# A change to a kernel

A Trainium2 kernel in raw Bass. Each change is traced through the code before it is run; then its result is given, and at the end why.

## The inputs

From the reference program:

~~~python
D_MODEL = 1024
BATCH = 1
SEQ = 256
DEPTH = 2
CHUNK = 64
N_META = 16
Q_BLOCK = 128
PAD = Q_BLOCK - N_META
N_A_LAYERS = DEPTH // 2
N_B_LAYERS = DEPTH - N_A_LAYERS
RMS_EPS = 1e-6
GN_EPS = 1e-5
ROPE_THETA = 10000.0
MASK_VALUE = -1e30
RET_HEADS = 4
RET_QK_DIM = D_MODEL // RET_HEADS
RET_V_DIM = 2 * D_MODEL // RET_HEADS
RET_IN = 2 * RET_HEADS * RET_QK_DIM + 2 * RET_HEADS * RET_V_DIM
MLA_HEADS = 8
MLA_NOPE = 128
MLA_ROPE = 64
MLA_V = 128
MLA_Q_RANK = 768
MLA_KV_RANK = 512
FFN_HIDDEN = ((8 * D_MODEL + 3 * 256 - 1) // (3 * 256)) * 256
DEPTH_2 = 1
H_A = 8
HD_A = 64
W_A = H_A * HD_A
MOBA_BLOCK = 256
MOBA_TOPK = 3
Q_CHUNK = 64
NUM_BUCKETS = 32
MAX_EXACT = NUM_BUCKETS // 2
MAX_DISTANCE = 128
H_B = 4
HD_B = 128
W_B = H_B * HD_B
CONV_K = 4
DN_CHUNK = 64
N_GROUPS = 4
EXPERTS_PER_GROUP = 8
TOPK_IN_GROUP = 2
D_FF_EXPERT = 256
D_IN = 3 * W_A + 4 * W_B + 2 * H_B + 2 * D_MODEL
N_MOD = 6
EPS = 1e-6
NEG = -1e30
_drawn_inputs = setup_inputs
def setup_inputs(seed=0):
    out = dict(first_inputs(seed))
    for name, value in second_inputs(seed + 1).items():
        if name != "x":
            out[name + "_2"] = value
    return out
def setup_inputs(seed=0):
    import zlib
    import numpy as np
    out = dict(_drawn_inputs(seed))
    spreads = {}
    factors = {'norm_mix_g': 3.749,
     'norm_ffn_g': 4.391,
     'ret_gn_g': 8.0,
     'mla_norm_kv_g': 8.0,
     'mla_kv_a_norm_g': 8.0,
     'mla_q_a_norm_g': 8.0,
     'rel_bias_2': 3.152,
     'final_norm_w_2': 7.78,
     'norm1_w_2': 8.0,
     'norm2_w_2': 4.781,
     'b_mod_2': 3.458,
     'onorm_w_2': 8.0,
     'b_rg_2': 8.0,
     'b_re_2': 23.304}
    for name, (base, spread) in spreads.items():
        noise = np.random.default_rng([zlib.crc32(name.encode()), seed]).standard_normal(out[name].shape)
        drawn = base * np.exp(spread * noise) if base else spread * noise
        out[name] = jnp.asarray(drawn.astype(out[name].dtype))
    for name, factor in factors.items():
        out[name] = (out[name] * factor).astype(out[name].dtype)
    return out
~~~

## The kernel

This version passes the check below. Parts that the changes do not touch are left out, as marked.

~~~python
import numpy as np
import concourse.bass as bass
from concourse import mybir
from concourse.alu_op_type import AluOpType as ALU
from contextlib import ExitStack
F32 = mybir.dt.float32
F32R = mybir.dt.float32r
I32 = mybir.dt.int32
ACT = mybir.ActivationFunctionType
AX = mybir.AxisListType
D = 1024
KD = 8
NMETA = 16
NX = 256
# ... lines 15 to 81 left out
    at, out = 0, {}
# ... lines 83 to 101 left out
NDEC = 656
# ... lines 103 to 106 left out
class Queue:
    def __init__(self, sem):
        self.sem, self.count, self.items, self.seen, self.clock = sem, 0, [], {}, 0.0
# ... lines 110 to 117 left out
    def wait_one(self, sem, n):
        self.clock = max(self.clock, WHEN.get((sem.name, n), 0.0) + 0.08)
        if self.seen.get(sem.name, 0) < n:
            self.seen[sem.name] = n
            self.items.append(lambda e: e.wait_ge(sem, n))
    def do(self, make, *after, cost=0.15):
        self.wait(*after)
        self.count += 1
        self.clock += cost
        WHEN[self.sem.name, self.count] = self.clock + 0.06
        self.items.append(lambda e: make(e).then_inc(self.sem, 1))
        return self.sem, self.count
# ... lines 130 to 147 left out
class Ring:
    busy = [0.0]
    def __init__(self, queue, sems):
        self.queue, self.sems, self.n = queue, sems, [0] * len(sems)
    def load(self, slot, out, in_, *after):
        self.n[slot] += 16
        sem, n = self.sems[slot], self.n[slot]
        self.queue.silent(lambda e: e.dma_start(out, in_).then_inc(sem, 16), *after)
        self.busy[0] = max(self.busy[0], self.queue.clock + 1.0) + width(out) * out.shape[0] * 4 / 360e3
        WHEN[sem.name, n] = self.busy[0] + 1.5
        return sem, n
# ... lines 159 to 162 left out
class Program:
    def __init__(self, nc, ctx, io):
        self.nc, self.ctx, self.io = nc, ctx, io
        self.sem = lambda name: ctx.enter_context(nc.semaphore(name))
        self.pe, self.act, self.dve, self.pool, self.sp = (Queue(self.sem(f"s_{n}")) for n in
                                                          ("pe", "act", "dve", "pool", "sp"))
        self.bank = [ctx.enter_context(nc.psum_tensor(f"bank{i}", [128, 512], F32)) for i in range(8)]
# ... lines 170 to 174 left out
        self.scratch_free = None
    def place(self, name, free, at, dtype=F32):
        size = 4
        for n in free:
            size *= n
        assert at % 32 == 0 and at >= SB0 and at + size <= SB1, (name, at, size)
        t = self.nc.alloc_sbuf_tensor_at(name, [128] + list(free), dtype, offset=at)
        return t, (at + size + 31) // 32 * 32
# ... lines 183 to 187 left out
    def now(self):
        return [(q.sem, q.count) for q in (self.pe, self.act, self.dve, self.pool)]
# ... lines 190 to 197 left out
    def tr(self, out, in_, ident, *after, last=False):
        f = lambda e: e.transpose(out, in_, ident)
        return self.pe.do(f, *after, cost=0.11) if last else self.pe.silent(f, *after, cost=0.11)
    def a(self, out, in_, func, *after, scale=1.0, bias=None, accum=None):
        kw = {"scale": scale}
        if bias is not None:
            kw["bias"] = bias
        if accum is not None:
            kw["accum_out"] = accum
        self.table(func)
        return self.act.do(lambda e: e.activation(out, in_, func, **kw), *after,
                           cost=0.1 + width(out) * 0.00083 + 0.09 * (bias is not None) + 0.09 * (not isinstance(scale, float)))
# ... lines 210 to 217 left out
    def stt(self, q, out, x, s, y, op0, op1, *after):
        return q.do(lambda e: e.scalar_tensor_tensor(out=out, in0=x, scalar=s, in1=y, op0=op0, op1=op1), *after,
                    cost=0.065 + min(width(out), 64) * 0.001 + width(out) * 0.00104)
# ... lines 221 to 229 left out
    def spawn(self, lane, *gens):
        for g in gens:
            self.lanes.setdefault(lane, []).append([g, None])
# ... lines 233 to 242 left out
    def step(self, lane):
        gens = self.lanes[lane]
        got = next(gens[0][0], "end")
# ... lines 246 to 259 left out
        for _ in range(STEPS[self.phase]):
# ... lines 261 to 276 left out
    def stream_init(self, at, nchunk):
# ... lines 278 to 288 left out
        self.raw_ring = Ring(self.sp, [self.sem(f"s_raw{i}") for i in range(NRAW + 2)])
# ... lines 290 to 338 left out
    def wide(self, banks, x, done):
        for k in range(len(x)):
# ... lines 341 to 345 left out
            for i, b in enumerate(banks):
# ... lines 347 to 351 left out
                got = self.mm(self.bank[b][:, :], hi[:, s], wl, False, end, last=True)
# ... lines 353 to 356 left out
    def group(self, bank, n, x, done):
        for k in range(len(x)):
            hi, lo, tok = self.wanted(x, k)
            end = k == len(x) - 1
            got = self.tile(bank, n, hi, lo, k == 0, end, self.bank_free[bank] if k == 0 else None, tok, last=end)
# ... lines 362 to 369 left out
    def groups(self, banks, n, x, done, at=None):
        toks = []
        for k in range(len(x)):
# ... lines 373 to 376 left out
            for b in banks:
                got = self.tile(b, n, hi, lo, k == 0, end, self.bank_free[b] if k == 0 else None, tok, last=end)
# ... lines 379 to 462 left out
def layer0(p):
    io, dve, pool, bank, free = p.io, p.dve, p.pool, p.bank, p.bank_free
    at = p.scratch
# ... lines 466 to 472 left out
    vraw, at = p.place("vraw", [4, NT], at)
    vtok, at = p.place("vtok", [3, 512], at)
    PT, at = p.place("PT", [NDEC], at)
    sg, at = p.place("sg", [4, NT], at)
    gm, at = p.place("gm", [2, NT], at)
    on, at = p.place("on", [3, 512], at)
    zt, at = p.place("zt", [2, NT], at)
    zh, at = p.place("zh", [16, NT], at, F32R)
    zl, at = p.place("zl", [16, NT], at, F32R)
# ... lines 482 to 491 left out
    st, at = p.place("bnst", [3, 6], at)
    mv, at = p.place("bnmv", [3, 2], at)
    rs, at = p.place("bnrs", [4, 3], at)
    sq, at = p.place("sq0", [NT], (at + 31) // 32 * 32)
    assert at <= SB1
    p.h_wait = None
    s_dec = Ring(p.sp, [p.sem("s_dec0"), p.sem("s_dec1")])
    s_cos = Ring(p.sp, [p.sem("s_cos")])
# ... lines 500 to 525 left out
        p.acc_free = done
# ... lines 527 to 535 left out
    zs = [None] * 16
# ... lines 537 to 552 left out
    def attention(hd, box):
# ... lines 554 to 568 left out
        pt = []
# ... lines 570 to 616 left out
        for i, (a, b) in enumerate(TILES):
            u = p.a(on[0:b - a, i, :], bank[ob[i]][0:b - a, :], ACT.Identity, t, z_done,
                    scale=rs[0:b - a, 1, i:i + 1], bias=rs[0:b - a, 3, i:i + 1])
# ... lines 620 to 690 left out
    dve, pool, bank, free = p.dve, p.pool, p.bank, p.bank_free
    layer = p.layer
    th, at = p.place(f"th{layer}", [KH, n], at, F32R)
    tl, at = p.place(f"tl{layer}", [KH, n], at, F32R)
    m1, at = p.place(f"m1_{layer}", [2, n], at)
    m3, at = p.place(f"m3_{layer}", [2, n], at)
    s1, at = p.place(f"s1_{layer}", [2, n], at)
    tp, at = p.place(f"tp{layer}", [2, n], at)
# ... lines 699 to 730 left out
        p.acc_free = [p.acc_free]
# ... lines 732 to 741 left out
def layer1(p, xq, xkv, norm):
    io, dve, pool, bank, free = p.io, p.dve, p.pool, p.bank, p.bank_free
    at = p.scratch
    ckvh, at = p.place("ckvh", [4, NT], at, F32R)
    ckvl, at = p.place("ckvl", [4, NT], at, F32R)
    cqh, at = p.place("cqh", [6, NX], at, F32R)
    cql, at = p.place("cql", [6, NX], at, F32R)
    ct, at = p.place("ct", [2, NT], at)
    kn, at = p.place("kn", [8, NT], at)
    kr, at = p.place("kr", [NT], at)
    xr, at = p.place("xr", [NT], at)
    yr, at = p.place("yr", [2, NT], at)
    vr = ct
    vt, at = p.place("vt", [3, 1024], at)
    qn, at = p.place("qn", [8, NX], at)
    qr, at = p.place("qr", [4, NX], at)
    R2, at = p.place("R2", [NT], at)
    sm, at = p.place("sm", [2, 416], at)
    ex, at = p.place("ex", [2, 416], at)
    mx, at = p.place("mx", [2, 8], at)
    pt1, at = p.place("pt1", [2, 384], at)
    pt0, _ = p.place("pt0", [2, NX], p.acc2_at)
# ... lines 764 to 767 left out
    tab, at = p.place("tab", [NTAB], at)
# ... lines 769 to 771 left out
    tab_in = Ring(p.sp, [p.sem("s_tab")]).load(0, tab[:, :], io["cst"][:, COFF["perm"]:COFF["perm"] + NTAB],
# ... lines 773 to 834 left out
    def values():
        for half in range(2):
            for hh in range(4):
# ... lines 838 to 846 left out
                if hh == 3:
                    p.need(lambda: ("R2", "col") in box, "norm")
                    for i, (a, b) in enumerate(TILES):
                        u = p.a(vt[0:b - a, i, 512 * half:512 * half + 512], bank[4 + i][0:b - a, :], ACT.Copy,
                                box[f"vt{i}"], box["R2", "col"][1],
                                scale=box["R2", "col"][0][0:b - a, i:i + 1])
# ... lines 853 to 870 left out
    def attend(h):
# ... lines 872 to 880 left out
        tm = []
# ... lines 882 to 888 left out
        for i, (o, n) in enumerate(((0, 144), (144, 272))):
            te.append(p.a(ex[:, i2, o:o + n], sm[:, i2, o:o + n], ACT.Exp, t, ptf[i2], scale=SC,
                          bias=mx[:, i2, 2 + i:3 + i], accum=mx[:, i2, 4 + i:5 + i]))
# ... lines 892 to 918 left out
    for pr in range(4):
# ... lines 920 to 944 left out
class Modulation:
    def __init__(self, p, at):
        self.p, self.step, self.limit = p, 0, MOD0
        self.bufs = []
# ... lines 949 to 951 left out
        self.out, at = p.place("msb", [512], at)
        self.ring = Ring(p.sp, [p.sem(f"s_wm{i}") for i in range(4)])
        self.inn, self.free, self.summed = {}, {}, None
        self.turned, self.hurry = 0, False
    def load(self, i):
        if i < self.limit and i not in self.inn:
            r, k = divmod(i, 8)
            c = r % 2 * (CW // 2)
            self.inn[i] = self.ring.load(i % 4, self.bufs[i % 4][:, :], self.p.io["wm"][r // 2 * 8 + k][:, c:c + CW // 2],
                                         self.free.get(i - 4), self.p.scratch_free)
# ... lines 962 to 967 left out
    def slabs(self):
        p = self.p
        bank = p.bank[7]
        while self.step < self.limit:
# ... lines 972 to 988 left out
            if k == 7:
# ... lines 990 to 995 left out
                if r % 2:
                    t = p.a(self.out[:, :], bank[:, :], ACT.Copy, t)
# ... lines 998 to 1012 left out
def bias_table(p, at):
    rb, at = p.place("rb", [8 + 768], at)
    row, at = p.place("brow", [384], at)
    s = Ring(p.sp, [p.sem("s_rb"), p.sem("s_rb2"), p.sem("s_skew")])
    t1 = s.load(0, rb[0:32, 0:8], p.io["relb"])
    t2 = s.load(1, rb[0:32, 8:776], p.io["onehot"])
    yield [t1, t2]
    t = p.mm(p.bank[7][0:8, 0:384], rb[0:32, 0:8], rb[0:32, 8:392], True, True, t1, t2, p.bank_free[7], last=True)
    t = p.stt(p.dve, row[0:8, :], p.bank[7][0:8, 0:384], 8.0, rb[0:8, 392:776], ALU.mult, ALU.add, t)
    p.bank_free[7] = [t]
    skew = p.io["skew"]
    src = row[0:8, :].unsqueeze(1).to_broadcast([8, 128, 384])
    p.skewed = s.load(2, bass.AP(tensor=skew.tensor, offset=0, ap=[[128 * 385, 8], [385, 128], [1, 384]]), src, t)
    p.outs.append(p.skewed)
def final_residual(p, ts):
# ... lines 1028 to 1031 left out
    def evac(m, b, tok):
# ... lines 1033 to 1035 left out
        na.add(hm, t, p.acc_free)
        read = na.read
        def then(u):
            xs[m] = (hi[:, m, :], lo[:, m, :], u)
            t = p.ts(p.dve, hm, hm, p.g("final_g")[:, m:m + 1], None, ALU.mult, None, u, read)
            nb.add(hm, t, p.acc_free)
# ... lines 1042 to 1047 left out
def modulation_columns(p):
# ... lines 1049 to 1057 left out
    def shift(*after):
        two = m[:, 0:8].unsqueeze(2).to_broadcast([128, 8, 2])
        w = p.a(hi[:, :, NX:NX + 2], two, ACT.Copy, *p.mod_done, *after)
        return p.tt(p.dve, lo[:, :, NX:NX + 2], two, hi[:, :, NX:NX + 2].bitcast(F32), ALU.subtract, w)
    p.shift = shift
def block2(p, xs, xd, na, nb):
    io, dve, pool, bank, free = p.io, p.dve, p.pool, p.bank, p.bank_free
    s0 = at = p.scratch
# ... lines 1066 to 1071 stand in the diff
    c0 = at
    pad, at = p.place("pad", [8, 260], at)
# ... lines 1074 to 1100 stand in the diff
    gates, _ = p.place("gates", [16, NX], p.xa_at)
    h1h, bt = p.place("h1h", [8, NX], p.xb_at, F32R)
    h1l, bt = p.place("h1l", [8, NX], bt, F32R)
    wba, bt = p.place("wba", [64], bt)
# ... lines 1105 to 1111 stand in the diff
        :, 0:128]
    box = {}
    R, Rp = rr[:, 0:NX], rr[:, NX:2 * NX]
    def factors():
        yield lambda: [na.last, nb.last] if nb.k == KD else None
        o = bank[7]
        for i, acc in enumerate((p.acc2, p.acc2, p.acc, p.acc)):
            d = p.mm(o[:, i:i + 1], acc[:, 128 * (i % 2):128 * (i % 2) + 128], p.ones[:, 0:1], True, True, na.last,
                     nb.last, free[7] if i == 0 else None, last=i == 3)
        p.acc_free = d
# ... lines 1122 to 1126 left out
        a = p.stt(dve, v[:, 0:2], v[:, 2:4], 1e-6, v[:, 0:2], ALU.mult, ALU.add, a, b)
        a = rsqrt(p, r, v, w, a)
        yield a
        for i in range(4):
            d = p.mm(o[:, 128 * i:128 * i + 128], r[:, i:i + 1].to_broadcast([128, 128]), p.ident, True, True, a,
                     free[7] if i == 0 else None, last=i == 3)
        box["RR"] = p.cp(dve, Rp, o[:, 0:NX], d, start)
        box["R"] = p.cp(dve, R, o[:, NX:2 * NX])
# ... lines 1135 to 1141 stand in the diff
    done = [0]
    def convolve(kind, i, e, x, c):
        s = e % 4
        ch = {1: 0, 0: 4, 2: 8}[kind] + i
        w = lambda j: conv[:, 12 * j + ch:12 * j + ch + 1]
        u = pad[:, e, :]
        out = vf[:, i, :] if kind == 2 else kq[:, 4 * kind + i, :]
        yield [x, t.get(("sd", s))]
        if c is not None:
            x = p.a(u[:, 3:3 + NX], u[:, 3:3 + NX], ACT.Identity, x, bias=c)
        y = p.a(out, u[:, 0:NX], ACT.Copy, x, start, scale=w(0))
# ... lines 1153 to 1155 left out
        z = p.stt(dve, out, u[:, 2:2 + NX], w(2), out, ALU.mult, ALU.add, z)
        z = t["pad", e] = p.stt(dve, out, u[:, 3:3 + NX], w(3), out, ALU.mult, ALU.add, z)
        y = p.a(sd[:, s, :], out, ACT.Tanh, z, scale=0.5)
        yield y
        z = p.stt(dve, out, sd[:, s, :], 1.0, out, ALU.add, ALU.mult, y, start)
# ... lines 1161 to 1163 left out
    def evac_conv(kind, i, b, tok, first=False):
# ... lines 1165 to 1170 left out
        if first:
            c = tk[:, 20, n:n + 1]
# ... lines 1173 to 1176 left out
        else:
            x = p.a(out, bank[b][:, 0:NX], ACT.Copy, tok, zero, t.get(("pad", e)))
            free[b] = [x]
            c = None
        p.spawn("conv%d" % (e % 4), convolve(kind, i, e, x, c))
    p.spawn("norms", d.normalise(0), d.normalise(1))
    p.spawn("scalars", d.scalars())
    for i in range(2):
        p.spawn(f"d{i}", d.tokens(i), d.matrices(i), d.inverse(i))
    p.spawn("scan", d.scan())
    p.groups([0, 1, 2, 3], NX + 2, xs, [lambda b, tok, i=i: evac_conv(0, i, b, tok, True) for i in range(4)])
    h1 = Parts(KD, "h10", "h11", "h12", "h13")
    tmp, _ = p.place("h1tmp", [4, NX], s0)
    def materialise(k):
        i = k % 4
        yield lambda: [box["RR"], xd[k]] if "RR" in box and xd[k] else None
        after = [xd[k], box.get(("sf", i)), start, box["RR"]]
        if i % 2:
            x = p.stt(dve, tmp[:, i, :], p.h[:, k, NMETA:NT], p.a1[:, k:k + 1], Rp, ALU.mult, ALU.mult, *after)
            yield x
            y = p.a(h1h[:, k, :], tmp[:, i, :], ACT.Identity, x, bias=p.modc[:, k:k + 1])
            yield y
            y = p.stt(dve, h1l[:, k, :], tmp[:, i, :], p.modc[:, k:k + 1], h1h[:, k, :].bitcast(F32), ALU.add,
                      ALU.subtract, y)
        else:
# ... lines 1202 to 1204 left out
            y = p.a(h1h[:, k, :], tmp[:, i, :], ACT.Copy, y)
# ... lines 1206 to 1209 left out
    for k in range(KD):
        p.spawn("h1%d" % (k % 4), materialise(k))
# ... lines 1212 to 1215 left out
    x = p.a(wbah[:, :], wba[:, :], ACT.Copy, win)
# ... lines 1217 to 1225 left out
    x = p.a(bas[0:8, :], out, ACT.Copy, x)
# ... lines 1227 to 1236 left out
        n[0] += 1
    def evac_z(i, b, tok):
        z = p.a(zs[:, i, :], bank[b][:, 0:NX], ACT.Tanh, tok, start, scale=0.5)
        t["z", i] = p.stt(dve, zs[:, i, :], zs[:, i, :], 1.0, bank[b][:, 0:NX], ALU.add, ALU.mult, z)
        free[b] = [t["z", i]]
    gt, dn = {}, {}
# ... lines 1243 to 1259 stand in the diff
    def evac_va(i, b, tok):
        dn["v", i] = p.a(vat[:, i, :], bank[b][:, :], ACT.Copy, tok, p.acc_free, box["R"], start)
        free[b] = [dn["v", i]]
    evacs = {"z": evac_z, "g": evac_gate, "q": lambda i, b, tok: evac_qk(("q", i), qa[:, i, :], b, tok),
             "k": lambda i, b, tok: evac_qk(("k", i), ka[:, i, :], b, tok)}
    for j, c in enumerate(ORDER):
# ... lines 1266 to 1274 left out
    def evac_b(i, b, tok):
        g = gates[:, 8 + i, :]
        half[i] = p.stt(dve, g, g, 1.0, bank[b][:, 0:NX], ALU.add, ALU.mult, tok, gt[8 + i])
        free[b] = [half[i]]
    def evac_a(i, b, tok):
        g = gates[:, i, :]
        x = p.stt(dve, g, g, 1.0, bank[b][:, 0:NX], ALU.add, ALU.mult, tok, gt[i])
        free[b] = [x]
        x = p.tt(pool, g, g, gates[:, 8 + i, :], ALU.add, x, half[i])
        p.spawn("ms", cut(i, x))
    def cut(i, x):
        yield x
        x = p.a(mh[:, i, :], gates[:, i, :], ACT.Copy, x)
        yield x
        x = p.tt(dve, ml[:, i, :], gates[:, i, :], mh[:, i, :].bitcast(F32), ALU.subtract, x)
        ms[i] = (mh[:, i, :], ml[:, i, :], x)
    for ups, evac in ((d.yb, evac_b), (ya, evac_a)):
        p.groups([0, 1, 2, 3], NX, ups, [lambda b, tok, i=i, evac=evac: evac(i, b, tok) for i in range(4)])
# ... lines 1293 to 1316 stand in the diff
            tx.append(p.a(sm[:, e, o:o + n], sm[:, e, o:o + n], ACT.Exp, t, scale=0.125,
                          bias=mx[:, e, 2 + i:3 + i], accum=mx[:, e, 4 + i:5 + i]))
        yield tx
        t = dve.do(lambda g: g.reciprocal(mx[:, e, 6:8], mx[:, e, 4:6]), *tx)
        te = []
        for i, (o, n) in enumerate(spans):
            te.append(p.ts(dve, sm[:, e, o:o + n], sm[:, e, o:o + n], mx[:, e, 6 + i:7 + i], None, ALU.mult,
                           None, t))
        yield te
# ... lines 1326 to 1338 stand in the diff
        if ("y", h ^ 1) in dn:
            ya[hp] = (yah[:, hp, :], yal[:, hp, :], [w, dn["y", h ^ 1]])
def heads(row, n):
    return row.unsqueeze(2).to_broadcast([128, 4, n])
def over(mat):
    return mat.unsqueeze(1).to_broadcast([128, 4, 128])
def four(ap):
    return ap.rearrange("p (h n) -> p h n", h=4)
class Delta:
# ... lines 1348 to 1352 left out
    def scalars(self):
        p, m, t = self.p, self.m, self.t
        dve, pool, bank, free, tk = p.dve, p.pool, p.bank, p.bank_free, m["tk"]
        c = lambda i: tk[:, i, :]
        c2 = lambda i: tk[:, i, :].rearrange("p (t h) -> p t h", t=2)
        small = lambda name: p.g(name).unsqueeze(1).to_broadcast([128, 2, 4])
        yield lambda: m["box"].get("ba")
        for i in range(2):
            a = p.tr(bank[7][:, 8 * i:8 * i + 8], m["bas"][0:8, 128 * i:128 * i + 128], p.ident[0:8, 0:8],
# ... lines 1362 to 1367 left out
        a3 = p.stt(dve, c(2), c(1), -1.0, c(1), ALU.mult, ALU.max, a2)
        b2 = p.a(c(3), c(2), ACT.Exp, a3, scale=-1.0)
        yield [b1, b2]
        a4 = p.ts(dve, c(0), c(0), 1.0, None, ALU.add, None, b1)
        t["beta"] = dve.do(lambda e: e.reciprocal(c(4), c(0)), a4)
# ... lines 1373 to 1376 left out
        a8 = dve.do(lambda e: e.reciprocal(c(8), c(5)), a5)
        a9 = p.tt(dve, c(7), c(7), c(8), ALU.mult, a7, a8)
        b4 = p.a(tk[:, 9, 0:4], p.g("alog"), ACT.Exp)
        yield [b3, b4]
        a10 = p.tt(dve, c(6), c(6), c(7), ALU.add, a9, b3)
        a11 = p.stt(dve, c(6), c(1), 0.0, c(6), ALU.max, ALU.add, a10)
        a12 = p.stt(dve, c2(10), c2(6), -1.0, tk[:, 9, 0:4].unsqueeze(1).to_broadcast([128, 2, 4]), ALU.mult,
                    ALU.mult, a11, b4)
# ... lines 1385 to 1389 left out
        p.mm(bank[7][:, 16:24], p.ones[0:64, :], tk[0:64, 10, :], True, True)
        x = p.mm(bank[6][:, 0:8], p.ones[64:128, :], tk[64:128, 10, :], True, True, free[6], last=True)
        x0 = p.cp(dve, tk[:, 12:15, :].rearrange("p a c -> p (a c)"), bank[7][:, 0:24], x)
        x1 = p.cp(dve, tk[:, 15, :], bank[6][:, 0:8])
# ... lines 1394 to 1396 left out
        t["gl"] = p.a(tk[:, 18:20, :], tk[:, 14:16, :], ACT.Exp)
# ... lines 1398 to 1400 left out
        self.beta, self.bG, self.ekd, self.gl = tk[:, 4, :], tk[:, 21, :], tk[:, 16, :], tk[:, 18:20, :]
        self.g, self.ng = tk[:, 10, :], tk[:, 11, :]
    def normalise(self, which):
        p, m, t = self.p, self.m, self.t
        dve, pool, bank, free = p.dve, p.pool, p.bank, p.bank_free
        kq, ss = m["kq"], m["ss"]
        for pair in range(2):
# ... lines 1408 to 1410 left out
            for e in range(2):
                i = 2 * pair + e
                ds.append(p.tt(pool, ss[:, e, :], kq[:, 4 * which + i, :], kq[:, 4 * which + i, :], ALU.mult, t["cv", which, i],
                               t.get(("ss", e))))
            yield ds
            col, x = self.lengths(b, ss, ds, 1.0, 4e-6)
            t["ss", 0] = t["ss", 1] = x
            yield x
            x = self.spread(b, col, x)
            for e in range(2):
                i = 2 * pair + e
                rr = bank[b][:, 256 * e:256 * e + 256]
                k = kq[:, 4 * which + i, :]
                if which:
                    d = p.stt(dve, k, k, 128.0 ** -0.5, rr, ALU.mult, ALU.mult, x)
                else:
                    d = p.tt(dve, k, k, rr, ALU.mult, x)
                t["kq", which, i] = d
            free[b] = [d]
    def lengths(self, b, ss, ds, a, c):
        p, t = self.p, self.t
        for i in range(4):
            x = p.mm(p.bank[b][:, i:i + 1], ss[:, i // 2, 128 * (i % 2):128 * (i % 2) + 128], p.ones[:, 0:1], True,
                     True, ds, p.bank_free[b] if i == 0 else None, last=i == 3)
        col = p.columns(12)
        x = p.ts(p.dve, col[:, 0:4], p.bank[b][:, 0:4], a, c, ALU.mult, ALU.add, x)
        p.bank_free[b] = [x]
        return col[:, 8:12], rsqrt(p, col[:, 8:12], col[:, 0:4], col[:, 4:8], x)
    def spread(self, b, col, *after):
        p = self.p
        for i in range(4):
# ... lines 1442 to 1447 stand in the diff
    def tokens(self, i):
        p, m, t = self.p, self.m, self.t
        dve, bank, free = p.dve, p.bank, p.bank_free
        yield lambda: [t["kq", 0, 3], t["bG"]] if ("kq", 0, 3) in t and "bG" in t else None
        b = 4 + i
        for h in range(4):
            x = p.tr(bank[b][:, 128 * h:128 * h + 128], m["kq"][:, h, 128 * i:128 * i + 128], p.ident,
                     t["kq", 0, h], free[b] if h == 0 else None, last=h == 3)
        c = slice(4 * i, 4 * i + 4)
        y = p.tt(dve, m["kbg"][:, i, :, :], four(bank[b][:, :]), heads(self.bG[:, c], 128), ALU.mult, x, t["bG"],
                 p.scratch_free)
        t["kd", i] = p.tt(dve, m["kd"][:, i, :, :], four(bank[b][:, :]), heads(self.ekd[:, c], 128), ALU.mult,
                          t["ekd"])
        t["kbg", i] = y
        free[b] = [t["kd", i]]
        yield lambda: t.get(("cv", 2, 3))
        for h in range(4):
            x = p.tr(bank[b][:, 128 * h:128 * h + 128], m["vf"][:, h, 128 * i:128 * i + 128], p.ident,
                     [t["cv", 2, j] for j in range(4)], free[b] if h == 0 else None, last=h == 3)
        t["vb", i] = p.stt(dve, m["vb"][:, i, :, :], four(bank[b][:, :]), 0.5,
                           heads(self.beta[:, 4 * i:4 * i + 4], 128), ALU.mult, ALU.mult, x, p.scratch_free)
        free[b] = [t["vb", i]]
    def matrices(self, i):
        p, m, t = self.p, self.m, self.t
        dve, pool, bank, free = p.dve, p.pool, p.bank, p.bank_free
        upper = m["mat"]("upper")
        kq, DD = m["kq"], four(m["DD"][:, :])
        s = slice(128 * i, 128 * i + 128)
        b4, b6 = 4 + i, 6 + i
        PT = m["PTd"]
        yield lambda: t["ng"] if ("cv", 1, 3) in t else None
        if "conv_done" not in m:
            m["conv_done"] = p.now()
            m["min"] = Ring(p.sp, [p.sem("s_masks")]).load(0, m["masks"][:, :], p.io["cst3"][:, 256:1280],
                                                           *m["conv_done"])
            p.router_in(m["conv_done"])
        for h in range(4):
            c = 4 * i + h
            o = bank[b4][:, 128 * h:128 * h + 128]
            p.mm(o, upper, self.g[:, c:c + 1].to_broadcast([128, 128]), True, False, t["ng"],
                 free[b4] if h == 0 else None)
            x = p.mm(o, self.ng[:, c:c + 1].to_broadcast([128, 128]), upper, False, True, last=h == 3)
        for h in range(4):
            y = p.mm(bank[b6][:, 128 * h:128 * h + 128], kq[:, h, s], kq[:, h, s], True, True, t["kq", 0, h],
                     free[b6] if h == 0 else None, last=h == 3)
        a = p.tt(dve, DD, four(bank[b4][:, :]), over(m["mat"]("m_lo")), ALU.add, x, t.get("DD"), m["conv_done"],
                 m["min"])
        a = p.a(m["DD"][:, :], m["DD"][:, :], ACT.Exp, a)
        b_ = p.stt(dve, PT[:, i, :, :], four(bank[b4][:, :]), -1.0, over(m["mat"]("m_up")), ALU.mult, ALU.add,
                   p.scratch_free)
        free[b4] = [b_]
        b_ = p.a(PT[:, i, :, :], PT[:, i, :, :], ACT.Exp, b_)
        a = p.tt(dve, m["N"][:, i, :, :], four(bank[b6][:, :]), DD, ALU.mult, a, y, p.scratch_free)
        free[b6] = [a]
        t["DD"] = a
        t["N", i] = p.tt(pool, m["N"][:, i, :, :], m["N"][:, i, :, :], heads(self.beta[:, 4 * i:4 * i + 4], 128),
                         ALU.mult, a)
        yield lambda: [b_, t["kq", 1, 3]] if ("kq", 1, 3) in t else None
        for h in range(4):
            y = p.mm(bank[b6][:, 128 * h:128 * h + 128], kq[:, h, s], kq[:, 4 + h, s], True, True,
                     [t["kq", 1, j] for j in range(4)], free[b6] if h == 0 else None, last=h == 3)
        t["PT", i] = p.tt(dve, PT[:, i, :, :], four(bank[b6][:, :]), PT[:, i, :, :], ALU.mult, y, b_)
        free[b6] = [t["PT", i]]
        for h in range(4):
            z = p.mm(bank[b4][:, 128 * h:128 * h + 128], self.g[:, 4 * i + h:4 * i + h + 1].to_broadcast(
                [128, 128]), upper, True, True, free[b4] if h == 0 else None, last=h == 3)
        z = p.a(m["eg"][:, i, :], bank[b4][:, :], ACT.Exp, z, p.scratch_free)
        free[b4] = [z]
        t["qg", i] = p.tt(pool, kq[:, 4:8, s], kq[:, 4:8, s], four(m["eg"][:, i, :]), ALU.mult, z, t["PT", i])
    def inverse(self, i):
        p, m, t = self.p, self.m, self.t
        dve, pool, bank, free = p.dve, p.pool, p.bank, p.bank_free
        N, T, Tt, Y, Bm = (m[n][:, i, :, :] for n in ("N", "T", "Tt", "Y", "Bm"))
        b4, b6 = 4 + i, 6 + i
        at = lambda b, h: bank[b][:, 128 * h:128 * h + 128]
# ... lines 1523 to 1530 left out
        for lev in (4, 8, 16, 32, 64):
# ... lines 1532 to 1537 left out
            if lev < 64:
                bt = p.tt(pool, Bm, N, over(m["mat"](f"lev{2 * lev}")), ALU.mult, x)
            yield y
            for h in range(4):
                z = p.mm(at(b4, h), T[:, h, :], Y[:, h, :], True, True, y, free[b4] if h == 0 else None, last=h == 3)
            for h in range(4 if lev < 64 else 0):
                x = p.mm(at(b6, h), Y[:, h, :], T[:, h, :], True, True, free[b6] if h == 0 else None, last=h == 3)
            b = p.tt(dve, Tt, Tt, four(bank[b4][:, :]), ALU.subtract, z)
            free[b4] = [b]
# ... lines 1547 to 1550 left out
        for h in range(4):
            x = p.mm(at(b4, h), Tt[:, h, :], m["vb"][:, i, h, :], True, True, a, b, t["vb", i],
                     free[b4] if h == 0 else None, last=h == 3)
# ... lines 1554 to 1556 left out
        t["U", i] = p.a(N, four(bank[b4][:, :]), ACT.Copy, x, bt)
        free[b4] = [t["U", i]]
        t["w", i] = p.cp(dve, Bm, four(bank[b6][:, :]), y)
        free[b6] = [t["w", i]]
    def scan(self):
        p, m, t = self.p, self.m, self.t
        dve, pool, bank, free = p.dve, p.pool, p.bank, p.bank_free
        U, wT, vn, kq, PT = m["N"], m["Bm"], m["Tt"], m["kq"], m["PTd"]
        state = (m["T"][:, 0, :, :], m["T"][:, 1, :, :])
        yield lambda: self.inverted()
        ready = self.inverted()
        s_in = None
        for n in range(4):
# ... lines 1570 to 1585 left out
            yield [v, t["qg", i], t["PT", i]]
            if n < 3:
                for h in range(4):
                    x = p.mm(bank[5][:, 128 * h:128 * h + 128], m["kd"][r, i, h, :], new[r, i, h, :], True, True, v,
                             t["kd", i], free[5] if h == 0 else None, last=h == 3)
# ... lines 1591 to 1595 left out
            for h in range(4):
                b = 6 + h // 2
                o = bank[b][:, 256 * (h % 2) + 64 * n:256 * (h % 2) + 64 * n + 64]
                if n:
                    p.mm(o, S[:, h, :], kq[:, 4 + h, c], True, False, t["qg", i])
                y = p.mm(o, new[r, i, h, :], PT[r, i, h, r], n == 0, True, v, t["PT", i], t["qg", i],
                         free[b] if n == 0 and h % 2 == 0 else None, last=h == 3)
        self.scanned = [v, y]
        for i in range(2):
            p.spawn(f"d{i}", self.output(i))
# ... lines 1606 to 1612 stand in the diff
        s = p.a(s2, bank[b][:, :].rearrange("p (h n) -> p h n", h=2), ACT.Square, self.scanned)
        yield s
# ... lines 1615 to 1625 stand in the diff
            self.yb[h] = (m["ybh"][:, h, :], m["ybl"][:, h, :], d2)
        free[b] = [d]
def router_in(p):
    p.wr, _ = p.place("wr6", [288], p.rv_at)
    p.c6, _ = p.place("c6", [200], p.xa_at + 16384)
    def load(after):
        ring = Ring(p.sp, [p.sem("s_wr"), p.sem("s_c6")])
        p.wr_in = ring.load(0, p.wr[:, :], p.io["wr"], after)
        p.c_in = ring.load(1, p.c6[:, :], p.io["cst6"], after)
    p.router_in = load
class Experts:
    def __init__(self, p):
        self.p = p
    def memory(self):
# ... lines 1640 to 1647 left out
        self.xr, _ = p.place("xr6", [4, NX], p.acc2_at)
# ... lines 1649 to 1651 left out
        at = p.xa_at
# ... lines 1653 to 1655 left out
        at = p.xb_at
# ... lines 1657 to 1662 left out
        self.S, A = p.place("S6", [2, 2, 256], A, F32R)
# ... lines 1664 to 1669 left out
        self.xs, _ = p.place("xs6", [1024], A)
# ... lines 1671 to 1677 left out
        self.ring = Ring(p.sp, [p.sem(f"s_we{i}") for i in range(len(slots))])
        self.inn, self.used = {}, {}
        self.next = 0
    def load(self, kinds, *after):
        n = len(self.slots)
        if self.next >= 96:
            return False
        s = self.next % n
        if self.slots[s][1] not in kinds:
            return False
        p, i = self.p, self.next
        self.inn[i] = self.ring.load(s, self.slots[s][0][:, :], p.io["we"][i],
                                     self.used[i - n] if i >= n else None, *after)
        self.next += 1
        return True
    def project(self, ms):
        p = self.p
        io, dve, pool, bank, free = p.io, p.dve, p.pool, p.bank, p.bank_free
# ... lines 1696 to 1701 left out
        for _ in range(8):
            self.load(("up",), *up)
        norm = Norm(p, p.acc, p.sq, NX, D, 1e-6)
        tr = {}
# ... lines 1706 to 1734 left out
        for _ in range(2):
# ... lines 1736 to 1751 left out
        dve, pool, bank, free = p.dve, p.pool, p.bank, p.bank_free
# ... lines 1753 to 1829 left out
    def run(self):
        p, v = self.p, self.v
        dve, pool, bank, free = p.dve, p.pool, p.bank, p.bank_free
# ... lines 1833 to 1843 left out
        def gather(q, ks):
            i = q % 2
            for k in ks:
# ... lines 1847 to 1852 left out
                if k % 2:
                    for j in (k - 1, k):
# ... lines 1855 to 1858 left out
                        else:
                            y = p.a(self.XT[:, j, :], o, ACT.Identity, x, reader.get("XT"),
                                    scale=p.a2[:, j:j + 1], bias=p.modc[:, 24 + j:25 + j])
# ... lines 1862 to 1894 left out
        self.order, self.at = (4, 5, 6, 7), 0
# ... lines 1896 to 1949 left out
        def scatter(pr, halves=(0, 1)):
# ... lines 1951 to 1966 left out
        for pr in range(16):
# ... lines 1968 to 1996 left out
    def rest(self):
# ... lines 1998 to 2002 left out
        p.pe, p.act, p.dve, p.pool, p.sp = (Queue(p.sem("s_rest_" + n)) for n in names)
# ... lines 2004 to 2006 left out
        p.pe, p.act, p.dve, p.pool, p.sp = main
# ... lines 2008 to 2013 left out
    def dense(self, ends, loads):
        p, v = self.p, self.v
        dve, pool, bank, free = p.dve, p.pool, p.bank, p.bank_free
# ... lines 2017 to 2021 left out
        for k in range(KD):
# ... lines 2023 to 2025 left out
            x = hd = p.a(h2[:, 256 * k:256 * k + 256], bank[4][:, 0:256], ACT.Identity, y, scale=p.a2[:, k:k + 1],
                         bias=p.modc[:, 24 + k:25 + k])
        ring = Ring(p.sp, [p.sem(f"s_rest_w{i}") for i in range(6)])
        last = ends
        for pr in range(16):
            got = [ring.load(j, w[j][:, :], p.io["we"][6 * pr + j], *last, *loads) for j in range(6)]
            for e in range(2):
                for t in range(2):
                    for k in range(KD):
                        x = p.mm(bank[4][:, :], h2[:, 256 * k + 128 * t:256 * k + 128 * t + 128],
                                 w[k // 2][:, 1024 * (k % 2) + 512 * e:1024 * (k % 2) + 512 * e + 512], k == 0, k == 7,
                                 hd, got, a, last=k == 7)
# ... lines 2038 to 2055 left out
    def tail(self):
        p, v = self.p, self.v
        io, dve, pool, bank, free = p.io, p.dve, p.pool, p.bank, p.bank_free
        done = self.scattered
        fw, at = p.place("fw", [1024], SB0)
        x3, at = p.place("x3", [2, 1024], at)
        ys, at = p.place("ys6", [2, 1024], at)
        ends = p.now()
        fw_in = Ring(p.sp, [p.sem("s_fwr")]).load(0, fw[:, :], bass.AP(tensor=io["fw"].tensor, offset=0,
# ... lines 2065 to 2078 left out
        ring = [p.sem(f"s_out{i}") for i in range(4)]
        for t in range(2):
            for half in range(2):
                s = slice(512 * half, 512 * half + 512)
                b = p.stt(dve, ys[:, t, s], x3[:, t, s], v("r4")[:, t:t + 1], fw[:, s], ALU.mult, ALU.mult, a, fw_in,
                          xs[t, half], sq)
                r = Ring(p.sp, [ring[2 * t + half]])
                p.outs.append(r.load(0, io["y"][128 * t:128 * t + 128, s], ys[:, t, s], b))
def program(nc, io, dump=None):
    with ExitStack() as ctx:
        p = Program(nc, ctx, io)
        at = p.stream_init(SB0, io["ws"].shape[0])
        p.h, at = p.place("h", [KD, NT], at)
# ... lines 2092 to 2103 left out
        p.vec, at = p.place("vec", [NV], at)
        cst, at = p.place("cst", [260], at)
        small, at = p.place("small", [88], at)
        p.cact, p.modc, p.fa = small[:, 0:8], small[:, 8:56], small[:, 56:64]
        p.a1, p.a2, p.g1h = small[:, 64:72], small[:, 72:80], small[:, 80:88]
        p.acc2_at = at
        p.acc2, at = p.place("acc2", [NX], at)
        p.sq2, at = p.place("sq2", [NX], at)
        p.R2, at = p.place("Rp", [NX], at)
        p.R, at = p.place("R", [NT], at)
        p.rv_at = at
# ... lines 2115 to 2120 stand in the diff
        p.scratch = at
        p.acc_free = None
        p.mod_done = [None] * 3
        p.g = lambda name: p.vec[:, VOFF[name]:VOFF[name] + dict(VEC)[name]]
        s_in = Ring(p.sp, [p.sem(f"s_in{i}") for i in range(5)])
        p.vec_in = s_in.load(0, p.vec[:, :], io["vec"])
        piece = lambda i, a, b: [s_in.load(i, p.h[:, a:b, :], io["h0"][:, a:b, :])] * (b - a)
# ... lines 2128 to 2131 left out
        p.cst_in = s_in.load(4, cst[:, :], io["cst"][:, 0:260])
        p.layer = 0
        xs, norm = layer0(p)
        p.scratch_free = p.now()
        p.phase = 1
        p.spawn("mod", bias_table(p, p.xb_at))
# ... lines 2138 to 2140 left out
        p.scratch_free = p.now()
# ... lines 2142 to 2144 left out
        p.scratch_free = p.now()
# ... lines 2146 to 2149 left out
        p.scratch_free = p.now()
# ... lines 2151 to 2159 left out
        p.sp.wait(*p.outs)
        block = ctx.enter_context(nc.Block())
        @block.sync
        def _(e):
            p.sp.run(e)
        @block.tensor
        def _(e):
            p.pe.run(e)
        @block.scalar
        def _(e):
            p.act.run(e)
        @block.vector
        def _(e):
            p.dve.run(e)
        @block.gpsimd
        def _(e):
# ... lines 2176 to 2294 left out
def kernel(**inputs):
# ... lines 2296 to 2299 left out
    io = {n: nc.dram_tensor(n, a.shape, F32, kind="ExternalInput").ap() for n, a in arrays.items()}
    io["skew"] = nc.dram_tensor("skew", (8 * 128 * 385,), F32, kind="Internal").ap()
    io["y"] = nc.dram_tensor("y", (NX, D), F32, kind="ExternalOutput").ap()
    program(nc, io)
    got = _run(nc, [arrays], core_ids=[0]).results[0]["y"]
    return got.reshape(1, NX, D)
~~~

## The check

Each version is built for the chip and then run in the instruction-level simulator with its race detector on. The run must end, and the outputs must be finite and agree with the reference within bounds. A version can fail by a data race, a semaphore race, a deadlock, NaN or inf, wrong values, a read of memory that it has not written, or a refusal by the build. The simulator fills memory that was never written with NaN and refuses most reads of bytes that still belong to an earlier tile. The race detector takes semaphore waits and drains, with what follows from them, as order. Queue order serves between TensorE's matmuls and transposes, except in the row-tile case below; on another engine it does not order a compute instruction's write after an earlier compute instruction's read, whatever the distance. It also counts as data races, when nothing orders them, two engines on one PSUM bank and 32-partition quadrant, reads included; two matmuls from different row tiles of one tiling mode into one bank and quadrant; and two Pool instructions in which different Q7 cores both read or both write the same 16 partitions, the cores being counted from each operand's start partition. A wait on an engine's compute instruction covers its earlier compute instructions. Most reads of SBUF or PSUM bytes last written under another tensor's name are refused, padding included.

## Change 1, to the kernel above

~~~diff
--- before.py
+++ after.py
@@ -1066,6 +1066,7 @@
     bufs = {}
     for n in ("vb", "kbg", "kd", "PTd", "N", "T", "Tt"):
         bufs[n], at = p.place(n, [2, 4, 128], at)
+    kq_at = at
     kq, at = p.place("kq", [8, NX], at)
     vf_at = at
     vf, at = p.place("vf", [4, NX], at)
@@ -1074,27 +1075,33 @@
     rr, at = p.place("rr", [2 * NX], at)
     sd, at = p.place("convt", [4, NX], at)
     Bm, ct = p.place("Bm", [2, 4, 128], c0)
-    y_at = ct
     Y, ct = p.place("Y", [2, 4, 128], ct)
-    d_at = ct
     DD, ct = p.place("DD", [512], ct)
     masks, ct = p.place("masks", [1024], ct)
     assert ct <= at
-    ss, at = p.place("ss", [2, NX], at)
+    eg_at = at
     eg, at = p.place("eg", [2, 512], at)
-    oss, _ = p.place("oss", [2, 2, NX], at - 4096)
     qa, at = p.place("qa", [4, NX], at)
     ka, at = p.place("ka", [4, NX], at)
     zs, at = p.place("zs", [4, NX], at)
-    cst, at = p.place("cst3", [256], at)
     tk, at = p.place("tk", [24, 8], at)
     mx, at = p.place("mxa", [2, 8], at)
-    bias, _ = p.place("bias", [8, NX], s0)
+    end_at = at
+    cst, at = p.place("cst3", [256], at)
+    ss, at = p.place("ss", [2, NX], at)
     vat, _ = p.place("vat", [2, 512], p.acc2_at)
-    sm, ct = p.place("sma", [2, 384], d_at)
-    pt, ct = p.place("pta", [2, 384], ct)
-    yah, _ = p.place("yah", [4, NX], y_at, F32R)
-    yal, _ = p.place("yal", [4, NX], vf_at, F32R)
+    sm, ct = p.place("sma", [2, 384], vf_at)
+    bias = [p.place("bias0", [NX], ct)[0]]
+    pt, ct = p.place("pta", [2, 384], kq_at)
+    bias.append(p.place("bias1", [NX], ct)[0])
+    ct = p.acc_at
+    for i in range(2):
+        b_, ct = p.place(f"bias{2 + i}", [NX], ct)
+        bias.append(b_)
+    yah, _ = p.place("yah", [4, NX], eg_at, F32R)
+    yal, _ = p.place("yal", [4, NX], end_at, F32R)
+    oT, _ = p.place("oT", [4, NX], s0)
+    oss, _ = p.place("oss", [2, 2, NX], s0 + 4096)
     ybh, _ = p.place("ybh", [4, NX], s0 + 12288, F32R)
     ybl, _ = p.place("ybl", [4, NX], s0 + 8192, F32R)
     bas, _ = p.place("bas", [NX], p.xa_at + 16 * NX * 4)
@@ -1105,7 +1112,7 @@
     wbah, bt = p.place("wbah", [64], bt, F32R)
     wbal, bt = p.place("wbal", [64], bt, F32R)
     start = p.scratch_free
-    ring = Ring(p.sp, [p.sem(f"s_b2{i}") for i in range(3)])
+    ring = Ring(p.sp, [p.sem(f"s_b2{i}") for i in range(2)])
     cin = ring.load(0, cst[:, :], io["cst3"][:, 0:256], start)
     win = ring.load(1, wba[:, :], io["wba"], start)
     mat = lambda name: (cst if C3OFF[name] < 256 else masks)[:, (C3OFF[name] + (0 if C3OFF[name] < 256 else -256)):][
@@ -1135,7 +1142,7 @@
         free[7] = [box["R"]]
     p.spawn("norm", factors())
     d = Delta(p, {"bas": bas, "box": box, "cin": cin, "masks": masks, "mat": mat, "kq": kq, "vf": vf, "ss": ss,
-                  "eg": eg, "oss": oss, "zs": zs, "tk": tk, "Bm": Bm, "Y": Y, "DD": DD, "ybh": ybh, "ybl": ybl, **bufs})
+                  "eg": eg, "oss": oss, "oT": oT, "zs": zs, "tk": tk, "Bm": Bm, "Y": Y, "DD": DD, "ybh": ybh, "ybl": ybl, **bufs})
     t = d.t
     conv = p.g("conv")
     zero = p.fill(pool, pad[:, :, 0:3], 0.0, start)
@@ -1243,17 +1250,12 @@
     def evac_gate(i, b, tok):
         gt[i] = p.a(gates[:, i, :], bank[b][:, 0:NX], ACT.Tanh, tok, scale=0.5)
         free[b] = [gt[i]]
-    def load_bias():
-        yield lambda: d.inverted()
-        dn["bias"] = ring.load(2, bias[:, :, :], bass.AP(tensor=io["skew"].tensor, offset=127,
-                                                         ap=[[384, 128], [128 * 385, 8], [1, 256]]),
-                               p.skewed, d.inverted())
     p.phase = 6
     p.later = {"moba0": MOBA, "moba1": MOBA, "d0": DLT, "d1": DLT, "scan": DLT}
     ya = Parts(4, "moba0", "moba1")
-    p.spawn("bias", load_bias())
+    biases = Ring(p.sp, [p.sem(f"s_bias{i}") for i in range(4)])
     for e in range(2):
-        p.spawn(f"moba{e}", moba(p, e, d, qa, ka, vat, bias, sm, mx, pt, yah, yal, ya, dn))
+        p.spawn(f"moba{e}", moba(p, e, d, qa, ka, vat, bias, biases, sm, mx, pt, yah, yal, ya, dn))
     def evac_qk(key, dst, b, tok):
         dn[key] = free[b] = p.a(dst, bank[b][:, 0:NX], ACT.Copy, tok, start)
         free[b] = [dn[key]]
@@ -1293,24 +1295,36 @@
         for i in range(4, 8):
             p.group(i % 4, NX, ups, lambda b, tok, evac=evac: evac(i, b, tok))
     p.drain("ms")
+    p.acc_free = p.now()
     return ms
-def moba(p, e, d, qa, ka, vat, bias, sm, mx, pt, yah, yal, ya, dn):
+def moba(p, e, d, qa, ka, vat, bias, biases, sm, mx, pt, yah, yal, ya, dn):
     dve, bank, free = p.dve, p.bank, p.bank_free
     b, r = 4 + e, slice(64 * e, 64 * e + 64)
     spans = ((0, 128), (128, 256))
     tr = pv = None
+    yield lambda: d.room()
+    room = d.room()
+    got = {}
+    def load(hp, *after):
+        if hp < 4:
+            i = 2 * (hp % 2) + e
+            src = bass.AP(tensor=p.io["skew"].tensor, offset=127 + (2 * hp + e) * 128 * 385, ap=[[384, 128], [1, 256]])
+            got[hp] = biases.load(i, bias[i][:, :], src, p.skewed, *after)
+    load(0, room, p.acc_free)
+    load(1, room, p.acc_free)
     for hp in range(4):
         h = 2 * hp + e
-        yield lambda: [dn["q", hp], dn["k", hp], dn["bias"]] if ("k", hp) in dn and "bias" in dn else None
+        yield lambda: [dn["q", hp], dn["k", hp], got[hp]] if ("k", hp) in dn else None
         p.mm(bank[b][:, 0:128], qa[r, hp, 0:128], ka[r, hp, 0:128], True, True, dn["q", hp], dn["k", hp], free[b])
         t = p.mm(bank[b][:, 128:384], qa[r, hp, 128:256], ka[r, hp, :], True, True, last=True)
         tm = []
         for i, (o, n) in enumerate(spans):
             tm.append(dve.do(lambda g, o=o, n=n, i=i, h=h: g.tensor_tensor_reduce(
-                out=sm[:, e, o:o + n], in0=bank[b][:, o:o + n], in1=bias[:, h, 256 - n:256], scale=1.0,
-                scalar=-3e38, op0=ALU.add, op1=ALU.max, accum_out=mx[:, e, i:i + 1]), t, dn["bias"], tr,
-                d.inverted(), p.scratch_free))
+                out=sm[:, e, o:o + n], in0=bank[b][:, o:o + n], in1=bias[2 * (hp % 2) + e][:, 256 - n:256], scale=1.0,
+                scalar=-3e38, op0=ALU.add, op1=ALU.max, accum_out=mx[:, e, i:i + 1]), t, got[hp], tr, room,
+                p.scratch_free))
         free[b] = [tm[1]]
+        load(hp + 2, tm[1])
         t = p.ts(dve, mx[:, e, 2:4], mx[:, e, 0:2], -0.125, None, ALU.mult, None, *tm)
         tx = []
         for i, (o, n) in enumerate(spans):
@@ -1326,13 +1340,13 @@
         p.tr(bank[b][:, 0:128], sm[:, e, 0:128], p.ident, te[0], free[b])
         p.tr(bank[b][:, 128:256], sm[:, e, 128:256], p.ident, te[1])
         tr = p.tr(bank[b][:, 256:384], sm[:, e, 256:384], p.ident, last=True)
-        ev = p.a(pt[:, e, :], bank[b][:, 0:384], ACT.Copy, tr, pv, d.inverted())
+        ev = p.a(pt[:, e, :], bank[b][:, 0:384], ACT.Copy, tr, pv, room)
         free[b] = [ev]
         yield lambda: [ev, dn["v", 0], dn["v", 1]] if ("v", 1) in dn else None
         p.mm(bank[b][r, 0:NX], vat[:, 0, 64 * h:64 * h + 64], pt[:, e, 0:256], True, False, ev, dn["v", 0], free[b])
         pv = p.mm(bank[b][r, 128:NX], vat[:, 1, 64 * h:64 * h + 64], pt[:, e, 256:384], False, True, dn["v", 1],
                   last=True)
-        u = p.a(yah[r, hp, :], bank[b][r, 0:NX], ACT.Copy, pv, d.inverted())
+        u = p.a(yah[r, hp, :], bank[b][r, 0:NX], ACT.Copy, pv, room)
         w = p.tt(dve, yal[r, hp, :], bank[b][r, 0:NX], yah[r, hp, :].bitcast(F32), ALU.subtract, u)
         free[b] = [w]
         dn["y", h] = w
@@ -1442,6 +1456,9 @@
             x = p.mm(p.bank[b][:, 128 * i:128 * i + 128], col[:, i:i + 1].to_broadcast([128, 128]), p.ident, True, True,
                      *after, p.bank_free[b] if i == 0 else None, last=i == 3)
         return x
+    def room(self):
+        names = [(n, i) for n in ("kd", "vb", "PT", "qg") for i in range(2)]
+        return [self.t[n] for n in names] if all(n in self.t for n in names) else None
     def inverted(self):
         t = self.t
         return [t["w", 0], t["w", 1], t["U", 0], t["U", 1]] if ("w", 0) in t and ("w", 1) in t else None
@@ -1606,7 +1623,7 @@
     def output(self, pr):
         p, m, t = self.p, self.m, self.t
         dve, pool, bank, free = p.dve, p.pool, p.bank, p.bank_free
-        oT, ss = m["kq"], m["ss"]
+        oT, oq = m["oT"], m["kq"]
         b, b4 = 6 + pr, 4 + pr
         yield self.scanned
         s2 = m["oss"][:, pr, :, :]
@@ -1615,11 +1632,11 @@
         col, x = self.lengths(b4, s2, [s], 4.0 / 128, 4e-6)
         yield x
         x = self.spread(b4, col, x)
-        y = p.a(oT[:, 4 + 2 * pr:6 + 2 * pr, :], bank[b4][:, :].rearrange("p (h n) -> p h n", h=2), ACT.Copy, x)
+        y = p.a(oq[:, 4 + 2 * pr:6 + 2 * pr, :], bank[b4][:, :].rearrange("p (h n) -> p h n", h=2), ACT.Copy, x)
         free[b4] = [y]
         for e in range(2):
             h = 2 * pr + e
-            d = p.stt(dve, oT[:, h, :], bank[b][:, 256 * e:256 * e + 256], p.g("onorm"), oT[:, 4 + h, :], ALU.mult,
+            d = p.stt(dve, oT[:, h, :], bank[b][:, 256 * e:256 * e + 256], p.g("onorm"), oq[:, 4 + h, :], ALU.mult,
                       ALU.mult, y)
             d2 = p.tt(pool, oT[:, h, :], oT[:, h, :], m["zs"][:, h, :], ALU.mult, d, t["z", h])
             d2 = p.split(m["ybh"][:, h, :], m["ybl"][:, h, :], oT[:, h, :], d2)
@@ -2115,6 +2132,7 @@
         at += 288 * 4
         p.col, at = p.place("col", [48], at)
         p.col_at = 0
+        p.acc_at = at
         p.acc, at = p.place("acc", [NT], at)
         p.sq, at = p.place("sq", [NT], at)
         p.ident, p.ones, p.sel4 = cst[:, 0:128], cst[:, 128:256], cst[:, 256:260]
~~~

### Trace

1. Inventory of the diff.
 - Layout: `kq_at` and `eg_at` recorded; `ss` and `cst` moved behind `mx`; `sm`+`bias0` on `vf`; `pt`+`bias1` on `kq`; `bias2`, `bias3` from `p.acc_at`; `yah` on `eg`; `yal` from `end_at`; `oT` at s0; `oss` at s0+4096.
 - `ring` drops from 3 to 2 semaphores; `s_bias0..3` are added; `load_bias` is removed.
 - `moba` gates on `d.room()`, loads one head of bias at a time, and uses `room` where `d.inverted()` stood. `p.acc_free = p.now()` ends the block.
 - `Delta.room` is new; `output` writes `oT` and keeps the spread factors in `oq` (kq). `p.acc_at` is recorded.

2. Bytes from s0. Seven buffers of 4096: vb 0, kbg 4096, kd 8192, PTd 12288, N 16384, T 20480, Tt 24576. kq is 28672..36864, vf 36864..40960, c0 = 40960. pad ends at 49280, rr at 51328, sd at 55424. Bm, Y, DD and masks end at 55296, so `assert ct <= at` holds. eg is 55424..59520, then qa, ka and zs to 71808, tk to 72576, mx to 72640 = `end_at`, cst to 73664, ss to 75712. The old layout ended at 75712 too. `yal` runs 72640..76736, 1024 bytes further. SB1 is not printed. The printed pieces of layer1 alone come to 71680 before `tab` and four hidden lines, so the total cannot be formed.

3. New overlays. sm is 36864..39936 and bias0 39936..40960, exactly vf. pt is 28672..31744 and bias1 ends at 32768, exactly kq[0:4]. bias2 and bias3 cover acc_at..+2048: all but the last 64 bytes of acc by bias2, those 64 and part of sq by bias3.

4. Is vf still read when sm or bias0 is written? Its late reader is the transpose loop in `tokens`. `t["vb", i]` waits for its last transpose, and `room` holds vb for i = 0 and 1. The sm write passes `room`; the bias0 DMA passes it through `load(0, room, p.acc_free)`. Closed.

5. kq[0:4]: late readers are the transposes before `kd`, the k·k products, and `kq[:, h, s], kq[:, 4 + h, s]` before `PT`. `t["PT", i]` waits for the last of those on y, and PE completes matmuls in program order. `scan` reads only `kq[:, 4 + h, c]`, at 32768 and above. `output` used to write kq[0:4] while pt would sit there; the diff moves that to `oT`, and `oq` touches only 4..7. No overlap remains.

6. eg under yah: the ACT Exp writes eg, the Pool product reads it and is `t["qg", i]`; both are in `room`, and `u` waits on `room`. The old `oss` alias of eg is gone. Closed by `pv, room`.

7. yal on cst and ss. `ss` is read by `lengths` before kq is normalised, upstream of PT. cst holds `upper`, used in `matrices`: its last use is the `z` product feeding eg, hence `qg`. Might `inverse`, now possibly still running, read another matrix in cst? The `mat` lookup is by `C3OFF < 256`, and cst has room for two matrices. In `matrices` m_lo is added after `m["min"]`, so it lies in masks; lines 1523 to 1530 are left out. Nothing printed shows a late read of cst.

8. bias2 and bias3 on acc and sq. `factors` reads acc after `na.last, nb.last` and sets `p.acc_free = d`. Is that set when moba loads? `room` needs kd, which needs the scalars, which wait for `m["box"].get("ba")`; that comes from h1, whose `materialise` needs `box["RR"]`, set after d. So `p.acc_free` is the PE token. Later, the experts' Norm uses acc and sq; `p.acc_free = p.now()` covers the DVE reads of bias, and those DVE reads waited for the DMAs. The use of acc_free inside `project` is left out.

9. Loads by hand, e = 0: hp 0 in slot 0 (16), hp 1 in slot 2 (16). After tm[1] of hp 0, `load(2, tm[1])` refills slot 0 to 32; after hp 1, slot 2 to 32; hp 2 and 3 call load(4), load(5), which do nothing. e = 1 uses slots 1 and 3. Each buffer has its own semaphore, and the refill follows a wait for 16, so counts never mix, in line with the Trainium skill's DMA page on one semaphore per in-flight slot. tm[0] is an earlier DVE instruction, covered by the wait on tm[1].

10. Source for h = 7: 127 + 7·49280 + 127·384 + 255 = 394110, below 394240. Per head it is the old pattern; row p begins at column 127−p of its 385-stride row, and the top column is 382, written by `p.skewed`, which is waited for. Reads `[:, 256 - n:256]` stay within 256 columns, all DMA-filled under the same name.

11. PSUM: moba uses bank 4+e, and now may interleave with `inverse(i)` on 4+i, where the full gate had kept them apart. Does any stage hold the bank across a yield before recording free? moba: product, two reads, `free[b] = [tm[1]]`; transposes, ev, free; pv, u, w, free; no yield inside any. inverse: the z products take `free[b4]`, the `Tt` subtraction reads, then `free[b4] = [b]`; the final `U` stage is the same pattern. Lines 1532 to 1537 and 1547 to 1550 are hidden; the printed parts all honour the record. The Trainium skill's PSUM page makes a same-bank access by two engines an error, and these waits separate them.

12. `output`: oT on vb. vb's last reader is the `Tt`·vb matmul, before U, before the scan; `self.scanned` holds a later PE token, and the ACT oss write waits on it. oss fills 4096..8192 (kbg, also read only by PE in `inverse`). ybl and ybh start at 8192 and 12288, so no meeting. The old bias at s0 is gone, so no DMA lands there.

13. Deadlock: SP now waits on `room`, then on tm[1], among the weight loads. Every token waited for belongs to an instruction already emitted, so emission order satisfies all waits. The generator gate `d.room()` depends only on the d, conv and norm lanes, none of which needs moba. `got[hp]` exists for 0 and 1 up front, and for 2 and 3 two trips ahead. No cycle.

14. Builder items: `place` needs multiples of 32; the offsets are. Three semaphores are added net. No printed use of `dn["bias"]` or `ring.load(2` survives. Names bias0..3 and oT are new.

15. Weighing: every replaced wait is matched by a `room` token ordered after the last printed reader. The riskiest new access is moba entering bank 4+e and writing yal while `inverse` still runs; the `free[b]` chain and `t["qg", i]` in `room` close it on the printed lines. The remaining doubt lies in hidden lines (cst users, SB1, experts' Norm). The forecast is a pass.

Verdict before the run: it passes the check (chance of passing: 80 in 100).

### Result

The version failed with a data race.

~~~text
RaceCondition: Single-core race (core 0)
READ(bias2_175) without proper synchronization with prior op WRITE(bias2_175) that updates s_bias2 to 16, but this READ only waited on s_bias2 >= 0. The prior op is SDMA packets on HWDGE queue of SP (qSPDynamicHW) engines 0,1,2,3,4,5,6,7,8,9,10,11,12,13,14,15 (#206 on engine 0).
Prior Instruction I-619 :  SP DMACopy out=[dt.float32@bias2_175_set:[[256, 128], [1, 256]]] in=[dt.float32@skew_set+98687:[[384, 128], [1, 256]]] queue=qSPDynamicHW mode=Copy oob_is_err=True cce_op=AluOpType.bypass single_packet=False ant_dge_precooked=True  update:S[s_bias2]+=16
Current Instruction I-15644 : DVE TENSOR_TENSOR_REDUCE_ADD_MAX wait:S[s_dve]>=1032 out=[dt.float32@sma_171_set:[[768, 128], [1, 128]], dt.float32@mxa_167_set:[[16, 128], [1, 1]]] in=[dt.float32@bank4_set:[[512, 128], [1, 128]], dt.float32@bias2_175_set+128:[[256, 128], [1, 128]], -300000000000000000000000000000000000000, 1] isa_opcode=174 verify=True op_name=TENSOR_TENSOR_REDUCE_ADD_MAX rd1_en=True subdim=0 shape=CustomDveShape.TTSS imm2=0.0 row=1 perf_max=0 stateful=False 
~~~

## Trying a fix

The message names a DVE read of bias2 in columns 128 to 255 with bank4, so e = 0 and the span (0, 128). The unawaited write is the load from skew+98687. As 127 + 2·49280 = 98687, it holds head 2, trip hp = 1. Trip 0 waits for got[0] on s_bias0, yet its instruction names bias2. The lambda in `tm.append(dve.do(` binds o, n, i and h, but the change's index `2 * (hp % 2) + e` reads `hp` free. `Queue.do` only stores the lambda; the block runs it after the generator ended, with hp = 3, hence slot 2 on every trip. Trace step 9 counted slots as if hp were fixed. The repair must bind hp at emission. The `load` helper passes its views as arguments and the reciprocal uses no loop variable, so neither needs mending.

~~~diff
--- before.py
+++ after.py
@@ -1320,5 +1320,5 @@
         tm = []
         for i, (o, n) in enumerate(spans):
-            tm.append(dve.do(lambda g, o=o, n=n, i=i, h=h: g.tensor_tensor_reduce(
+            tm.append(dve.do(lambda g, o=o, n=n, i=i, hp=hp: g.tensor_tensor_reduce(
                 out=sm[:, e, o:o + n], in0=bank[b][:, o:o + n], in1=bias[2 * (hp % 2) + e][:, 256 - n:256], scale=1.0,
                 scalar=-3e38, op0=ALU.add, op1=ALU.max, accum_out=mx[:, e, i:i + 1]), t, got[hp], tr, room,
~~~

With hp bound, trips 0 and 2 read slot e and trips 1 and 3 read slot 2 + e, the slots whose counts they await; the refill after tm[1] then follows the true reader. The lambda no longer uses h, so dropping its binding is harmless. No byte, count or wait is added. What remains is a second fault hidden by this one: left-out readers of cst, left-out bank records in `inverse`, or the later use of acc and sq. Chance of passing: 86 in 100.

The patched version passed the check.

The pass confirms that binding `hp` removes the race, and that no second fault stops the check; the patched version was not run on a chip. The patch cures the fault: each read names the buffer whose load it awaits. It adds no wait and gives up nothing of the change, neither the bias loads per head nor the earlier `room` gate. The dropped `h=h` had no reader left, and the printed code shows no other place to mend.

## Why change 1 failed

Python's late binding decides the case: a stored lambda takes a free loop variable at the value it has when the lambda runs, while waits are fixed during tracing. Before the change, `bias[:, h, 256 - n:256]` was protected by `h=h`. A chip would be harmed too: at `hp` 0 and 2 the buffer read is not the one loaded for that head, so even a completed DMA supplies the wrong bias.

The trace in hindsight. Step 9 fell short. Its "Each buffer has its own semaphore, and the refill follows a wait for 16, so counts never mix" holds for the loads and the waits, but it took for granted that the instruction reads the slot of the current `hp`. Step 8 had already stated it outright, in "those DVE reads waited for the DMAs", which is false for the reads of the first and third trips: they name slot 2 + e but wait only on the semaphore of slot e. Step 10 rests on the same assumption in "Reads `[:, 256 - n:256]` stay within 256 columns, all DMA-filled under the same name". None of the three quoted the lambda's head.

The evidence was printed: `g, o=o, n=n, i=i, h=h` omits `hp` just as the new `in1` stops using `h`, and `self.items.append(lambda e: make(e).then_inc(self.sem, 1))` defers the call. Step 13 lists too few lanes: `room` needs `kd`, which waits for `t["bG"]` of the `scalars` lane and so, as step 8 says, for h1; the printed code of these does not wait for moba, so its conclusion is not harmed. Step 15's claim that every replaced wait was matched by a `room` token is inexact, since the wait on `dn["bias"]` became one on `got[hp]`, and it missed the read itself, and its "The remaining doubt lies in hidden lines" was false, since the fault stood in a printed line. The offset 394110 of step 10 and the net three semaphores of step 14 hold on a recount.

To carry over. Where instructions are built by deferred lambdas, check each changed operand for loop variables that are not bound as defaults, and evaluate them at their final values against waits that were computed during tracing.
